# A change to a kernel

A Trainium2 kernel in raw Bass. Each change is traced through the code before it is run; then its result is given, and at the end why.

## The inputs

From the reference program:

~~~python
D_MODEL = 1024
BATCH = 1
SEQ = 256
DEPTH = 2
RMS_EPS = 1e-6
Q_BLOCK = 128
NEG_INF = -1e30
T5_BUCKETS = 32
T5_MAX_EXACT = T5_BUCKETS // 2
T5_MAX_DISTANCE = 1024
DIFF_HEADS = 4
DIFF_HEAD_DIM = 64
DIFF_QK_WIDTH = DIFF_HEADS * 2 * DIFF_HEAD_DIM
DIFF_V_WIDTH = DIFF_HEADS * 2 * DIFF_HEAD_DIM
MOBA_HEADS = 4
MOBA_HEAD_DIM = 128
MOBA_BLOCK = 256
MOBA_TOPK = 3
MOBA_Q_CHUNK = 32
MOBA_WIDTH = MOBA_HEADS * MOBA_HEAD_DIM
MLA_HEADS = 8
MLA_Q_RANK = 256
MLA_KV_RANK = 128
MLA_NOPE_DIM = 64
MLA_ROPE_DIM = 32
MLA_V_DIM = 64
MLA_WIDTH = MLA_HEADS * MLA_V_DIM
ROPE_THETA = 10000.0
N_BRANCH = 3
BRANCH_WIDTH = 512
N_BIAS_HEADS = DIFF_HEADS + MOBA_HEADS
D_FF = 4 * D_MODEL
IN_SPLITS = (DIFF_QK_WIDTH, DIFF_QK_WIDTH, DIFF_V_WIDTH,
             MOBA_WIDTH, MOBA_WIDTH, MOBA_WIDTH,
             MLA_Q_RANK, MLA_KV_RANK, MLA_ROPE_DIM,
             N_BRANCH * D_MODEL)
IN_OFFSETS = tuple(sum(IN_SPLITS[:i + 1]) for i in range(len(IN_SPLITS) - 1))
def setup_inputs(seed=0):
    out = dict(first_inputs(seed))
    for name, value in second_inputs(seed + 1).items():
        if name != "x":
            out[name + "_2"] = value
    return out
def setup_inputs(seed=0):
    import zlib
    import numpy as np
    out = dict(_drawn_inputs(seed))
    spreads = {}
    factors = {'mla_q_norm': 6.193,
     'mla_kv_norm': 3.008,
     'dn_a_log_2': 5.673,
     'dn_norm_2': 64.0,
     'rk_w2_2': 8.0,
     'rk_a0_2': 4.594,
     'rk_k_k_2': 24.247,
     'rk_k_a_2': 9.051,
     'rk_ln_w_2': 64.0,
     'rk_ln_b_2': 64.0,
     'hy_conv_b_2': 8.0,
     'hy_ffn_b1_2': 7.375,
     'hy_ffn_b2_2': 5.408,
     'hy_ffn_b3_2': 5.146,
     'hy_ffn_freq_2': 8.0,
     'hy_deltas_2': 5.603,
     'ple_norm_2': 4.477,
     'ln_g_2': 4.058,
     'ln_b_2': 3.922}
    for name, (base, spread) in spreads.items():
        noise = np.random.default_rng([zlib.crc32(name.encode()), seed]).standard_normal(out[name].shape)
        drawn = base * np.exp(spread * noise) if base else spread * noise
        out[name] = jnp.asarray(drawn.astype(out[name].dtype))
    for name, factor in factors.items():
        out[name] = (out[name] * factor).astype(out[name].dtype)
    return out
~~~

## The kernel

This version passes the check below. Parts that the changes do not touch are left out, as marked.

~~~python
import math
import numpy as np
import concourse.bass as bass
from concourse import mybir
from concourse.alu_op_type import AluOpType as ALU
FP32 = mybir.dt.float32
FP32R = mybir.dt.float32r
INT32 = mybir.dt.int32
ACT = mybir.ActivationFunctionType
AX = mybir.AxisListType
P = 128
S = 256
# ... lines 13 to 50 left out
SLOTS = 4
AHEAD = 2
PIECE = 2048
LINES = 256
# ... lines 55 to 109 left out
    out["reverse"] = (p + c == P - 1)
    out["minus_t"] = tiles(-np.linspace(0.0, 1.0, S, dtype=f32)[:, None])
    out["not_first"] = np.where(p == 0, NEG, 0.0)
    tl = np.linspace(0.0, 1.0, S, dtype=f32)[:, None]
    fb = np.linspace(1e-4, 15, 16, dtype=f32)[None, :]
    an = (f32(2.0 * math.pi / S) * np.arange(S, dtype=f32)[:, None] * fb).astype(f32)
    feats = np.zeros((P, S))
    feats[:HY_EMB] = np.concatenate([tl, np.cos(an), -np.sin(an)], -1).T
    out["feats"] = feats
    stage = lambda name: ("all" if name in ("ident", "ones", "pairs", "head_sel") else
                          "first" if name in ("flip", "causal", "bucket", "inv_freq", "lam") else
                          "even" if name[:4] in ("same", "unit", "sele", "side", "rk_m", "stri", "leve") else "odd")
    return {which: {name: np.ascontiguousarray(v, dtype=f32) for name, v in out.items() if stage(name) == which}
            for which in ("all", "first", "even", "odd")}
def offsets(sets):
    out, most, start = {}, 0, 0
    for which, tables in sets.items():
        at = start
        for name, a in tables.items():
            out[name] = (at, a.shape[1])
            at += a.shape[1]
        if which == "all":
            start = at
        most = max(most, at + (N_BIAS * SCORE_W + 8 if which == "first" else 0))
    return out, most
def split(ap, *dims):
    if len(dims) == 1:
        return ap
    names = "abcde"[:len(dims)]
    return ap.rearrange(f"p ({' '.join(names)}) -> p {' '.join(names)}", **dict(zip(names, dims)))
class Signal:
    def __init__(self, counts, nc, name, step=1):
        self.counts, self.name, self.sem, self.step, self.n = counts, name, nc.alloc_semaphore(name), step, 0
        counts.signals[name] = self
    def __call__(self, *event):
        self.n += self.step
        self.same(*event)
        return self.sem, self.step
    def same(self, *event):
        if event:
            assert event not in self.counts.made, event
            self.counts.made[event] = (self.name, self.n)
class Engine(Signal):
    def __init__(self, counts, nc, name, engine):
        super().__init__(counts, nc, name)
        self.engine, self.passed = engine, {}
    def wait_ge(self, *events):
        for event in events:
            name, value = (self.name, self.n) if event is self else self.counts.value(event)
            if value > self.passed.get(name, 0):
                self.passed[name] = value
                self.engine.wait_ge(self.counts.signals[name].sem, value)
class Counts:
    def __init__(self, first=None):
        self.first, self.made, self.signals, self.banks = first, {}, {}, {}
    def value(self, event):
        if event in self.made:
            return self.made[event]
        return self.first.made[event] if self.first else ("", 0)
    def bank(self, use):
        return self.first.banks[use] if self.first else 0
class Kernel:
    def __init__(self, nc, dram, table_at, table_words, counts):
        self.nc, self.dram, self.table_at, self.counts = nc, dram, table_at, counts
        self.T = Engine(counts, nc, "tensor_done", nc.tensor)
        self.V = Engine(counts, nc, "vector_done", nc.vector)
        self.A = Engine(counts, nc, "scalar_done", nc.scalar)
        self.G = Engine(counts, nc, "gpsimd_done", nc.gpsimd)
        self.SP = Engine(counts, nc, "sync_done", nc.sync)
        self.slot_loaded = [Signal(counts, nc, f"slot{j}_loaded", 16) for j in range(SLOTS)]
        self.x_loaded, self.skew_loaded, self.cols_loaded, self.small_loaded, self.rows_loaded, self.scratch_stored, self.out_stored = [
            Signal(counts, nc, name, 16) for name in ("x_loaded", "skew_loaded", "cols_loaded", "small_loaded", "rows_loaded",
                                                      "scratch_stored", "out_stored")]
        self.tables_loaded, self.pre_loaded, self.post_loaded = [
            Signal(counts, nc, name, 16) for name in ("tables_loaded", "pre_loaded", "post_loaded")]
        words = (nc.sbuf_usable_end - nc.sbuf_base) // 4 - 64
        self.words = words
        nc.alloc_sbuf_tensor("memory", [P, words], FP32)
        self.origin = nc.sbuf_base - 4 * words
        assert self.origin % 32 == 0
# ... lines 190 to 197 stand in the diff
        self.pieces, self.piece, self.held = [], {}, {}
        self.cut_high = self.cut_low = self.loaded = 0
    def take(self, *dims):
        n = int(np.prod(dims))
        at = -(-self.top // 8) * 8
        self.top = at + n
        assert self.top <= self.words, (self.top, self.words)
        return split(self.words_at(at, n), *dims)
    def words_at(self, at, n, dtype=FP32, name=None):
        self.places += 1
        return self.nc.alloc_sbuf_tensor_at(name or f"place{self.places}", [P, n], dtype, offset=self.origin + 4 * at)[:]
    def start_at(self, past):
        self.top += (past - self.origin - 4 * self.top) % LINES // 4
    def take_parts(self, name, *dims, past=LINES // 4):
        n = int(np.prod(dims))
        parts = []
        for part in ("high", "low"):
            self.start_at(past)
            self.top += n
            assert self.top <= self.words
            parts.append(split(self.words_at(self.top - n, n, FP32R, f"{name}_{part}"), *dims))
        return tuple(parts)
    def table(self, name):
        at, n = self.table_at[name]
        return self.tables[:, at:at + n]
    def inclusive(self, d):
        return self.table(f"rk_mask{d}")[:, P:2 * P]
    def strict(self, d):
        return self.table(f"rk_mask{d}")[:, 2 * P:3 * P]
    def claim(self, *use, bank=None, warm=0):
        if bank is None:
            bank = self.turn % self.ring
            self.turn += 1
        if self.bank_use[bank] is not None:
            self.T.wait_ge(("free", *self.bank_use[bank]))
        self.bank_use[bank] = use
        self.counts.banks[use] = bank
        for _ in range(warm):
            self.nc.tensor.matmul(self.banks[bank][:, 0:P], self.table("ident"), self.table("ident"), start=True, stop=True)
        return self.banks[bank]
    def bank(self, *use):
        return self.banks[self.counts.bank(use)]
    def plan(self, name, dims, src):
        self.piece[name] = len(self.pieces)
        self.pieces.append((dims, src))
    def hold(self, name, *events):
        self.held[self.piece[name]] = events
    def blank(self):
        self.pieces.append(None)
    def columns(self, name, w, first, n=S):
        self.plan(name, (KT, n), w[:, :, first:first + n])
    def rows(self, name, w, tile, tiles, first, n):
        self.plan(name, (tiles, n), w[:, tile:tile + tiles, first:first + n])
    def by_rows(self, name, w, first, n=WB):
        for half in range(2):
            self.rows((*name, half), w, half * KT // 2, KT // 2, first, n)
    def size(self, p):
        return int(np.prod(self.pieces[p][0]))
    def halves(self, p):
        n = self.size(p)
        half = n // 2 // 128 * 128
        return ((0, half), (half, n)) if half else ((0, n),)
    def load_piece(self):
        p, nc, SP = self.loaded, self.nc, self.SP
        self.loaded += 1
        if self.pieces[p] is None:
            return
        dims, src = self.pieces[p]
        before = [q for q in range(p % SLOTS, p, SLOTS) if self.pieces[q] is not None]
        if before:
            SP.wait_ge(("used", before[-1]))
        SP.wait_ge(*self.held.get(p, ()))
        slot = p % SLOTS
        nc.sync.dma_start(split(self.raw[slot][:, 0:self.size(p)], *dims), src).then_inc(*self.slot_loaded[slot]("loaded", p))
    def load_up_to(self, name):
        while self.loaded <= self.piece[name]:
            self.load_piece()
    def load_beyond(self, name):
        last = min(self.piece[name] + 1 + SLOTS, len(self.pieces))
        while self.loaded < last:
            self.load_piece()
    def high_of_next(self):
# ... lines 280 to 285 left out
        high = self.cut[p % SLOTS][0]
        A.wait_ge(("loaded", p))
        for j, (lo, hi) in enumerate(self.halves(p)):
            nc.scalar.activation(high[:, lo:hi], self.raw[p % SLOTS][:, lo:hi], ACT.Copy).then_inc(*A("high", p, j))
    def low_of_next(self):
# ... lines 291 to 296 left out
        high, low = self.cut[p % SLOTS]
        for j, (lo, hi) in enumerate(self.halves(p)):
            V.wait_ge(("high", p, j))
            nc.vector.tensor_tensor(low[:, lo:hi], self.raw[p % SLOTS][:, lo:hi], high[:, lo:hi].bitcast(FP32),
# ... lines 301 to 308 left out
    def weights(self, name, *dims):
# ... lines 310 to 312 left out
        return p, [split(part[:, 0:n], *dims) for part in self.cut[p % SLOTS]]
# ... lines 314 to 318 left out
    def pair(self, use, piece, xT, ready, kt=KT, bank=None, warm=0):
        T = self.T
        b = self.claim(*use, bank=bank, warm=warm)
        p, w = self.weights(piece, kt, S)
# ... lines 323 to 329 left out
    def token_major(self, use, pieces, xT, n, ready):
# ... lines 331 to 333 left out
        for name, m in pieces:
            p, w = self.weights(name, m, n)
# ... lines 336 to 349 left out
    def token_tile(self, use, pieces, t, xT, n, ready, last):
        T = self.T
        for half in range(len(pieces)):
            parts = pieces[half]
            b, k0, kt = self.claim(*use, half, t), 0, sum(m for _, m in parts)
            for name, m in parts:
                p, w = self.weights(name, m, n)
# ... lines 357 to 443 left out
class FirstPlaces:
    def __init__(self, k, x):
# ... lines 446 to 455 left out
        self.hT = k.take_parts("hT", KT, S)
# ... lines 457 to 470 left out
        self.branchT = k.take_parts("branchT", 3 * 4, S)
# ... lines 472 to 477 left out
        self.lowT = k.take_parts("lowT", 3, S)
# ... lines 479 to 585 left out
def by_tiles_tensor(k, f, name, ready, between=None):
    T = k.T
    for t in range(TT):
        b = k.claim(*name, t, warm=6 if between and t == 0 else 0)
        for j, (part, m) in enumerate(k.halves_of(name)):
            if between and (t, j) == (0, 1):
                between()
            p, w = k.weights(part, m, WB)
# ... lines 594 to 649 left out
def queries_tensor(k, f, l):
    T = k.T
    p, uq = k.weights(("uq", l), 2, 768)
# ... lines 653 to 667 left out
def keys_tensor(k, f, l):
    nc, T = k.nc, k.T
    p, ukv = k.weights(("ukv", l), 2 * WB)
# ... lines 671 to 693 left out
def gate_tensor(k, f, l, n):
    T = k.T
    b = k.claim("gate", l, n, bank=6 + n % 2)
    p, w = k.weights(("gate", l, n), KT, S)
# ... lines 698 to 706 left out
def branch_tensor(k, f, l, g, half):
    T = k.T
    p, w = k.weights(("branch", l, g, half), 4, WB)
# ... lines 710 to 799 left out
def mlp_tensor(k, f, l):
    nc, T = k.nc, k.T
    acc = [k.claim("mlp", l, t, half, bank=2 * t + half) for t in range(TT) for half in range(2)]
    for i in range(TURNS):
# ... lines 804 to 806 left out
        for t, j in [(t, j) for t in range(TT) for j in range(2)] if end else [(None, j) for j in range(2)]:
            p, w = k.weights(("down", l, i, j), 2, D)
# ... lines 809 to 883 left out
        at, cut = t * D + half * WB, slice(half * WB, (half + 1) * WB)
# ... lines 885 to 902 left out
        at, cut = t * D + half * WB, slice(half * WB, (half + 1) * WB)
# ... lines 904 to 1206 left out
        cut, n = slice(half * WB, (half + 1) * WB), 48 + 2 * t + half
# ... lines 1208 to 1411 left out
class ClosePlaces:
    def __init__(self, k, i, x, mixed, hT, free_at):
# ... lines 1414 to 1420 left out
        self.pT = k.take_parts(f"pT{i}", TT, S)
# ... lines 1422 to 1454 left out
def close_tensor(k, i, c, meanwhile=None):
# ... lines 1456 to 1461 left out
    for half in range(2):
        banks = {t: k.claim("ple_gate", i, half, t) for t in CLOSE_ORDER[i]}
        for j, (name, m) in enumerate(k.halves_of(("ple_gate", i, half))):
            p, w = k.weights(name, m, WB)
# ... lines 1466 to 1482 left out
    cut = slice(half * WB, (half + 1) * WB)
# ... lines 1484 to 1501 left out
        cut = slice(half * WB, (half + 1) * WB)
# ... lines 1503 to 1551 left out
        cut = slice(half * WB, (half + 1) * WB)
# ... lines 1553 to 1589 left out
        cut = slice(half * WB, (half + 1) * WB)
# ... lines 1591 to 1601 left out
        cut = slice(half * WB, (half + 1) * WB)
# ... lines 1603 to 1620 left out
class EvenPlaces:
    def __init__(self, k, x):
# ... lines 1623 to 1625 left out
        k.start_at(LINES // 4)
        m_at = k.top
        self.hT = k.take_parts("hT_even", KT, S)
# ... lines 1629 to 1669 left out
        k.top = k.slots_at + 2 * 2 * PIECE
# ... lines 1671 to 1673 left out
        assert k.top == k.slots_at + SLOTS * 2 * PIECE
# ... lines 1675 to 1729 left out
def silu_tensor(k, e, which):
    T = k.T
    banks = [k.claim("silu", which, t, bank=6 + t) for t in range(TT)]
    for half in range(2):
        p, w = k.weights(("silu", which, half), KT // 2, WB)
# ... lines 1735 to 1742 left out
def shifted_tensor(k, e):
    T = k.T
    for n in range(7):
        b = k.claim("shifted", n, bank=6 + n % 2)
        p, w = k.weights(("shifted", n), KT, S)
# ... lines 1748 to 1885 left out
        cut = slice(c * P, (c + 1) * P)
# ... lines 1887 to 1917 left out
        cut, tag = slice(c * P, (c + 1) * P), ("dn", d, step)
# ... lines 1919 to 2020 left out
    cut, tag = slice(c * P, (c + 1) * P), ("rk", d, step)
# ... lines 2022 to 2037 left out
    d, step, cut, tag, M, values = sums_of_unit(k, e, n)
# ... lines 2039 to 2049 left out
    d, step, cut, tag, M, values = sums_of_unit(k, e, n)
# ... lines 2051 to 2059 left out
    d, step, cut, tag, M, values = sums_of_unit(k, e, n)
# ... lines 2061 to 2068 left out
    d, step, cut, tag, M, values = sums_of_unit(k, e, n)
# ... lines 2070 to 2085 left out
    cut, tag = slice(c * P, (c + 1) * P), ("rk", d, step)
# ... lines 2087 to 2154 left out
        cut = slice(t * P, (t + 1) * P)
# ... lines 2156 to 2700 left out
        cut = slice(h * P, (h + 1) * P)
# ... lines 2702 to 2708 left out
        cut = slice(h * P, (h + 1) * P)
# ... lines 2710 to 2933 left out
class OddPlaces:
    def __init__(self, k, x, even_close):
# ... lines 2936 to 2938 left out
        self.hT = k.take_parts("hT_odd", KT, S)
# ... lines 2940 to 2959 left out
        assert k.top <= k.slots_at + 2 * 2 * PIECE
# ... lines 2961 to 3056 left out
def odd_w_out_tensor(k, o, banks, j):
    T, ready, m = k.T, k.turned("mixedT", 1), KT // 2
    for half, t in ((0, 0), (1, 0), (0, 1), (1, 1)) if j else ((0, 0), (0, 1), (1, 0), (1, 1)):
        p, w = k.weights(("w_out_2", 1, half, j), m, WB)
# ... lines 3061 to 3260 left out
    nc, V, mag, cut = k.nc, k.V, o.mag[n][hf], HALVES[hf]
# ... lines 3262 to 3277 left out
    nc, V, cut = k.nc, k.V, HALVES[hf]
# ... lines 3279 to 3300 left out
    nc, V, cut = k.nc, k.V, HALVES[hf]
# ... lines 3302 to 3453 left out
        cut = slice(half * WB, (half + 1) * WB)
# ... lines 3455 to 3515 left out
~~~

## The check

Each version is built for the chip and then run in the instruction-level simulator with its race detector on. The run must end, and the outputs must be finite and agree with the reference within bounds. A version can fail by a data race, a semaphore race, a deadlock, NaN or inf, wrong values, a read of memory that it has not written, or a refusal by the build. The simulator fills memory that was never written with NaN and refuses most reads of bytes that still belong to an earlier tile.

## Change 1, to the kernel above

~~~diff
--- before.py
+++ after.py
@@ -190,8 +190,9 @@
         self.top = self.places = 0
         self.banks = [nc.alloc_psum_tensor(f"bank{j}", [P, 512], FP32)[:] for j in range(8)]
         self.bank_use, self.turn, self.ring = [None] * 8, 0, 8
+        self.start_at(LINES // 4)
         self.slots_at = self.top
-        self.cut = [self.take_parts(f"weights{j}", PIECE, past=LINES // 2) for j in range(SLOTS)]
+        self.cut = [self.take_parts(f"weights{j}", PIECE, past=LINES // 4) for j in range(SLOTS)]
         self.raw = [self.words_at(self.top - ((SLOTS - 1 - j) * 2 + 1) * PIECE, PIECE) for j in range(SLOTS)]
         self.tables_at = self.top
         self.tables = self.take(table_words)
~~~

### Trace

1. The hunk in `Kernel.__init__` has two edits. It adds `self.start_at(LINES // 4)` before `self.slots_at = self.top`. It also changes `past` for the four weight slots from `LINES // 2` (128) to `LINES // 4` (64). Touched: SBUF addresses of `cut`, `raw`, `tables` and everything taken later, and the value `slots_at`. No semaphore, PSUM bank, shape, dtype or instruction is altered.

2. Added `start_at(64)`. The rule is `self.top += (past - self.origin - 4 * self.top) % LINES // 4`. At the call `top` is 0, so the pad is `((64 - origin) % 256) // 4` words. `origin` is set and `self.words` exists before the call, so no name is missing. With origin at 0 modulo 256 the pad is 16 words. `assert self.origin % 32 == 0` makes every such pad a multiple of 8 words, at most 56.

3. Slots by hand, origin at 0 modulo 256. Before: `slots_at` = 0, while the first slot began at word 32 (byte 128), because `take_parts` padded after `slots_at` was stored. After: `slots_at` = 16. Slot 0 high is at 16, low at 2064. Slot 1 high is at 4112, low at 6160. Slot 2 high is at 8208. Slot 3 high is at 12304, low at 14352, and the top is 16400. A part is 8192 bytes, which is 32 times 256, so no later pad appears.

4. Does `raw` still lie on the low parts? `self.top - ((SLOTS - 1 - j) * 2 + 1) * PIECE` gives 16400 - 7*2048 = 2064 for j = 0, 6160 for j = 1, and 16400 - 2048 = 14352 for j = 3. These are the low starts of step 3. The in-place cut is still `tensor_tensor(low, raw, high)` over identical ranges. `V.wait_ge(("high", p, j))` precedes each half, and the ScalarE read of `raw` carries the increment for that event. Equal start and equal step keep the overlap exact, with no shifted overlap created.

5. Is the moved operand legal? Byte phase 64 is a multiple of 4, so FP32R and FP32 are element-aligned under the Trainium skill's SBUF page on operand start alignment. The sync-queue DMA into `raw` is plain FP32 with no transpose. The 256-byte phase carries no correctness rule in the code.

6. Even stage: `k.top = k.slots_at + 2 * 2 * PIECE`, then `assert k.top == k.slots_at + SLOTS * 2 * PIECE`. In step 3's numbers these are 8208 and 16400. Word 8208 is exactly the start of slot 2, and 16400 is exactly the end of slot 3. Before, the area was 8192 to 16384, whose first 32 words lay in slot 1's low part, so the new numbers remove an overlap. Can the equality break? Plain `take` rounds to 8 words, and 8208 is a multiple of 8, so it adds nothing. A default `take_parts` starts at phase 64, which 8208 already has, so its first pad is 0. The allocations in between are left out, so only these two forms can be checked.

7. Odd stage: `assert k.top <= k.slots_at + 2 * 2 * PIECE`. The starting top is left out. The bound moves with `slots_at`, and its end is exactly the start of slot 2. No printed line tightens it.

8. Could the bytes after the slots collide? `tables_at = self.top` follows the slots, and `table`, `inclusive` and `strict` index through `self.tables`, so they move together. Later `take` and `take_parts` calls start from `top`. `m_at = k.top` in `EvenPlaces` comes after its own `start_at`, so it is also relative. The raw places alias the slots by the same formula as before. No absolute word number is printed.

9. Space: the prefix changes from `((128 - origin) % 256) // 4` to `((64 - origin) % 256) // 4` words. That is 16 words fewer for most origins, and 48 words (192 bytes) more when origin is at 96 or 128 modulo 256. Later phase pads can absorb some of it. The total cannot be formed because the later sizes are left out; the growth is small at worst.

10. Ordering: `load_piece` still waits for `("used", before[-1])` and for `held` before reusing a slot, and all counts are unchanged. Slots 2 and 3 and the even-stage places share bytes as before, now without the spill into slot 1. Slot 3 ends where the even area ends, so the holds by piece cover whole slots.

11. Weighing: no printed line yields a new race, an unwritten read or an illegal operand. The riskiest access is the even-stage area over slots 2 and 3, closed by the matching bounds 8208 and 16400 under its equality assertion. The remaining risk is a build assertion in lines left out. The forecast is a pass.

Verdict before the run: it passes the check (chance of passing: 86 in 100).

### Result

The version passed the check. It also gave the right result on a Trainium2 chip.

## Why change 1 passed

A near version read memory that it had not written, or went out of bounds:

~~~text
RuntimeError: Attempt to read data for sbuf tensor weights1_low_52 (id: 10) accessed memory that's potentially conflicting with
  - place98_148 (line 208, 
~~~

From that version to this one:

~~~diff
--- before.py
+++ after.py
@@ -191,4 +191,5 @@
         self.banks = [nc.alloc_psum_tensor(f"bank{j}", [P, 512], FP32)[:] for j in range(8)]
         self.bank_use, self.turn, self.ring = [None] * 8, 0, 8
+        self.start_at(LINES // 4)
         self.slots_at = self.top
         self.cut = [self.take_parts(f"weights{j}", PIECE, past=LINES // 4) for j in range(SLOTS)]
~~~

`take_parts` pads to a byte phase before it places a part. `EvenPlaces` instead computes its area from `slots_at`: `k.top = k.slots_at + 2 * 2 * PIECE`, or 8192 words further. That is the start of slot 2 only if `slots_at` is the start of slot 0.

The near version uses `past=LINES // 4` but stores `slots_at` before the pad. With a pad of d words, slot 1's low part ends at `slots_at` + 8192 + d. A place taken at `slots_at` + 8192 then lies in its last d words. The message fits: a read of `weights1_low_52` meets `place98_148`. That this place is an even-stage one is likely; the message does not say so.

The added `self.start_at(LINES // 4)` makes the pad before storing `slots_at`. The first part's own pad is then zero. Each part is 8192 bytes, a multiple of 256, so later pads are zero too. Slot 2 starts exactly at `slots_at` + 8192.

The kernel before the change had no such line. An origin at phase 128 would explain its pass, since `past=LINES // 2` then pads nothing while 64 pads 48 words. The origin is not printed, so this is likely, not shown. The rule comes from the code and the message.

The trace in hindsight. Steps 3 and 6 decided it: the even area starts where slot 2 starts.

Step 6 is likely false where it says "the new numbers remove an overlap", and step 10 repeats it with "now without the spill into slot 1". Both rest on the guess of an origin at 0 modulo 256. A spill of this kind stopped the near version, while the kernel before the change passed. At origin phase 128 its slot 0 began at `slots_at`, slot 1 ended at 8192, and there was no overlap.

The result settles the doubts of steps 6, 7 and 9 about assertions in left-out lines and about space. It also settles operand legality on the chip for this run.

To carry over. When a change alters the alignment of buffers that later code reaches by a stored base plus a fixed size, check that the base is stored after the padding, and compute the pad from the real origin phase.
